# A change to a kernel

A Trainium2 kernel in raw Bass. Each change is traced through the code before it is run; then its result is given, and at the end why.

## The inputs

From the reference program:

~~~python
D_MODEL = 1024
BATCH = 1
SEQ = 256
DEPTH = 2
F32 = jnp.float32
CHUNK = 64
N_EVEN = (DEPTH + 1) // 2
N_ODD = DEPTH // 2
NORM_EPS = 1e-6
A_Q_HEADS = 8
A_KV_HEADS = 2
A_GROUP = A_Q_HEADS // A_KV_HEADS
A_HEAD_DIM = D_MODEL // 16
A_WINDOW = 128
A_WINDOW_CHUNKS = A_WINDOW // CHUNK
B_HEADS = 4
B_DK = D_MODEL // 8
B_DV = D_MODEL // 8
C_HEADS = 8
C_DK = D_MODEL // 16
C_DV = D_MODEL // 16
C_CONV = 4
D_HEADS = 4
D_DK = D_MODEL // 16
D_DV = D_MODEL // 8
ROPE_BASE = 10000.0
MOE_GROUPS = 4
MOE_EXPERTS_PER_GROUP = 8
MOE_TOP_K = 2
MOE_HIDDEN = D_MODEL // 8
EVEN_SPLITS = (A_Q_HEADS * A_HEAD_DIM, A_KV_HEADS * A_HEAD_DIM, A_KV_HEADS * A_HEAD_DIM,
               B_HEADS * B_DK, B_HEADS * B_DK, B_HEADS * B_DV, B_HEADS * B_DV)
EVEN_IN = sum(EVEN_SPLITS)
EVEN_MIX = A_Q_HEADS * A_HEAD_DIM + B_HEADS * B_DV
C_QKV = C_HEADS * (2 * C_DK + C_DV)
ODD_IN = sum(ODD_SPLITS)
ODD_MIX = C_HEADS * C_DV + D_HEADS * D_DV
~~~

The reference program's inputs, by name, type and shape:

~~~text
x: float32 [1, 256, 1024]
mix_norm: float32 [2, 1024]
moe_norm: float32 [2, 1024]
ev_w_in: float32 [1, 1024, 2816]
ev_w_out: float32 [1, 1024, 1024]
a_q_gain: float32 [1, 64]
a_k_gain: float32 [1, 64]
a_sinks: float32 [1, 8]
b_lb_logits: float32 [3, 512]
b_out_gain: float32 [1, 128]
od_w_in: float32 [1, 1024, 3600]
od_w_out: float32 [1, 1024, 1024]
c_conv_w: float32 [1, 4, 1536]
c_a_log: float32 [1, 8]
c_dt_bias: float32 [1, 8]
c_out_gain: float32 [1, 64]
d_out_gain: float32 [1, 4, 128]
d_out_bias: float32 [1, 4, 128]
moe_w_rg: float32 [2, 1024, 4]
moe_b_rg: float32 [2, 4]
moe_w_re: float32 [2, 1024, 32]
moe_b_re: float32 [2, 32]
moe_w_gate: float32 [2, 4, 8, 1024, 128]
moe_w_up: float32 [2, 4, 8, 1024, 128]
moe_w_down: float32 [2, 4, 8, 128, 1024]
~~~

## The kernel

This version passes the check below. Parts that the changes do not touch are left out, as marked.

~~~python
from contextlib import ExitStack
import numpy as np
import concourse.bass as bass
from concourse import mybir
F32 = mybir.dt.float32
F32R = mybir.dt.float32r
U8 = mybir.dt.uint8
ALU = mybir.AluOpType
ACT = mybir.ActivationFunctionType
AX = mybir.AxisListType.X
P = 128
T = 256
NT = T // P
D = 1024
KT = D // P
CH = 64
# ... lines 17 to 19 left out
G, E = 4, 8
SLOTS = 4
SLOT = 3 * D
UNITS = 6
UNIT = D
C_ID, C_TRIU, C_SLOW, C_STRIU, C_ONES, C_NEG, C_IOTA = (i * P for i in range(7))
# ... lines 26 to 36 left out
QUADS = 8
# ... lines 38 to 40 left out
NTD_SLOT = 1
# ... lines 42 to 84 left out
LOGITS = (4, 6)
def program(nc, x, mix_norm, moe_norm, ev_w_in, ev_w_out, a_q_gain, a_k_gain, a_sinks, b_lb_logits,
# ... lines 87 to 90 left out
    with ctx:
# ... lines 92 to 108 left out
        X = sb("X", [P, NT, D])
        CT = sb("CT", [P, C_END])
        MK = sb("MK", [P, len(LEVELS), P], U8)
        MKC = sb("MKC", [P, 6, CH], U8)
# ... lines 113 to 126 left out
        RB = BC[:, 88:160].rearrange("p (l n) -> p l n", l=2)
        ident = CT[:, C_ID:C_ID + P]
# ... lines 129 to 142 left out
        HTL = m.take("HTL", [P, KT, T], F32R)
# ... lines 144 to 174 left out
        SL = m.take("SL", [P, 12, T])
# ... lines 176 to 185 left out
        XC = at("XC", [P, 2, 8, 64], ht + 4096)
        QC = at("QC", [P, 2, 8, 64], ht + 12288)
        YC = at("YC", [P, 8, NT, 64], gb)
        NTD = at("NTD", [P, 8, 384], base + NTD_SLOT * SLOT * 4)
# ... lines 190 to 211 left out
        SIL = m.take("SIL", [P, 2, P])
        HID = m.take("HID", [P, 2, P])
# ... lines 214 to 217 left out
        PS = ctx.enter_context(nc.psum_tensor("PS", [P, 8, 512], F32))
        sems = {}
        cnt = {}
        def sem(name):
            if name not in sems:
                sems[name] = ctx.enter_context(nc.semaphore(name))
            return sems[name]
        def done(ins, name, n=1):
            ins.then_inc(sem(name), n)
            cnt[name] = cnt.get(name, 0) + n
            return cnt[name]
        def linker(eng, name):
            def link(ins, also=None):
                if also is not None:
                    eng.wait_ge(sem(also), done(ins, also))
                else:
                    eng.wait_ge(sem(name), done(ins, name))
# ... lines 235 to 262 left out
        NORM_BANK = (0, 1, 2, 3, 6, 7, 1, 2)
# ... lines 264 to 464 left out
        def split_hi(act, i, j):
# ... lines 466 to 476 left out
            done(nc.scalar.activation(hi, raw, ACT.Copy, scale=1.0 if gain is None else gain), "unit_hi")
# ... lines 478 to 493 left out
        def product(ps, ah, al, bh, bl, start, stop):
            nc.tensor.matmul(ps, ah, bh, start=start, stop=False)
            nc.tensor.matmul(ps, ah, bl, start=False, stop=False)
            return nc.tensor.matmul(ps, al, bh, start=False, stop=stop)
# ... lines 498 to 538 left out
        MOV, MOF, MSL, MGS, MOG, MRS, MGR = mw(32), mw(2), mw(40), mw(10), mw(64), mw(10), mw(80)
# ... lines 540 to 548 left out
        MSQ, GC = sm(4), sm(2 * KT)
        NH, MS, MSE, RS, MSC = sm(64), sm(2), sm(2), sm(2), sm(6)
# ... lines 551 to 557 left out
        def rsqrt(pool, link, name, out, ss, tmp, scale, n=1, rows=slice(0, P)):
# ... lines 559 to 567 left out
        def _(pool):
# ... lines 569 to 609 left out
            for c in range(2):
                rows = slice(CH * c, CH * c + CH)
                link(nc.gpsimd.tensor_copy(MKC[rows, :, :], MKF[rows, 0:6, rows]), also="mask")
            link(nc.gpsimd.memset(RST[:, :], 1.0))
            done(nc.gpsimd.memset(RST[:, :].rearrange("p (c t) -> p c t", t=CH)[:, :, 0:1], 0.0), "b_rst")
# ... lines 615 to 621 left out
            for L in range(2, 9):
# ... lines 623 to 636 left out
                elif L == 7:
                    v, dv = (a.rearrange("p (n c) -> p n c", c=P) for a in (bf, d))
                    done(nc.gpsimd.tensor_copy(dv[:, :, CH:], v[:, :, CH:]), "b_d")
                    done(nc.gpsimd.tensor_tensor(out=dv[:, :, 0:CH], in0=v[:, :, CH - 1:CH].to_broadcast([P, 8, CH]),
                                                 in1=v[:, :, 0:CH], op=ALU.subtract), "b_d")
                else:
                    v, dv = LB[:, :, :], d.rearrange("p (h t) -> p h t", h=4)
                    sh = [P, 4, CH]
# ... lines 645 to 668 left out
            for c in range(2):
                rows = slice(CH * c, CH * c + CH)
                pool.wait_ge(sem("hT_ps"), 20)
                link(nc.gpsimd.tensor_copy(YC[rows, :, :, :].rearrange("p h i t -> p (h i) t"),
                                           bc(ident[rows, rows], 1, [CH, 16, CH])), also="c_yi")
# ... lines 674 to 695 left out
            for i in range(NT):
                link(nc.gpsimd.memset(UT[CH:P, 2 * i, :, 0:CH], 0.0), also="c_uz")
# ... lines 698 to 700 left out
            for g in range(2):
                hs = slice(4 * g, 4 * g + 4)
                pool.wait_ge(sem(f"c_Y{g}"), 5)
                link(nc.gpsimd.tensor_copy(UT[CH:P, 0::2, hs, CH:P], YC[CH:P, hs, :, :].rearrange("p h i t -> p i h t")), also="c_ys")
# ... lines 705 to 712 left out
        def _(act):
# ... lines 714 to 726 left out
            def norm_hi(layer, kb):
                for k in (2 * kb, 2 * kb + 1):
                    act.wait_ge(sem("hT_ps"), 12 * layer + k + 1)
                    done(nc.scalar.activation(HTH[:, k, :], PS[:, NORM_BANK[k], 0:T], ACT.Copy,
                                              scale=GC[:, KT * layer + k:KT * layer + k + 1]), "hT_hi")
            def lhs_hi(n, pieces):
                for at, kb, bank in pieces:
                    act.wait_ge(sem("hT_ps"), 12 * (n // 2) + 8 + at + 1)
                    done(nc.scalar.activation(HTH[:, 2 * kb:2 * kb + 2, :], PS[:, bank, :].rearrange("p (k t) -> p k t", k=2),
                                              ACT.Copy), "hT_hi")
            def evacuate(layer, c):
                kind, c0, w = CHUNKS[layer][c]
                o = outs_before[layer, "in", c]
                for n in range(NT if kind == "tok" else w // P):
                    chunk_done(act, layer, "in", c)
                    ps = PS[:, bank_of(layer, "in", c, n), :]
                    if kind == "tok":
                        dst = (TM[:, n, c0 - 1536:c0 - 1536 + w] if layer else
                               TA[:, n, c0:c0 + w] if c0 < 768 else TB[:, n, c0 - 1792:c0 - 1792 + w])
                        done(nc.scalar.activation(dst, ps[:, 0:w], ACT.Copy), "proj_ev")
                    elif layer:
                        act.wait_ge(sem("c_pad"), 1)
                        done(nc.scalar.activation(CB[:, 3 * c + n, 3:3 + T], ps[:, 0:T], ACT.Copy), "proj_ev")
                    else:
                        blk = (c0 - 768) // P + n
                        if blk < 4:
                            nc.scalar.activation(TQ[:, blk, :], ps[:, 0:T], ACT.Tanh, scale=0.5)
                            done(nc.scalar.activation(QR[:, blk, :], ps[:, 0:T], ACT.Copy), "proj_ev")
                        else:
                            done(nc.scalar.activation(TF[:, blk - 4, :], ps[:, 0:T], ACT.Tanh, scale=0.5), "proj_ev")
# ... lines 757 to 776 left out
            def router_input(l):
                def transposed(b):
                    act.wait_ge(sem("m_T"), 4 * l + b + 1)
                    done(nc.scalar.activation(HTF[:, 2 * b:2 * b + 2, :],
                                              PS[:, ROUTER_T[l] + b % 2, :].rearrange("p (k t) -> p k t", k=2),
                                              ACT.Copy), "m_ht")
# ... lines 783 to 788 left out
                def gather_hi(c):
                    _, c0, w = OUT_CHUNKS[c]
                    done(nc.scalar.activation(HH[:, :, :].rearrange("p i (k q) -> p i k q", k=KT)[:, :, :, c0 // KT:(c0 + w) // KT],
                                              X[:, :, c0:c0 + w].rearrange("p i (q k) -> p i k q", k=KT), ACT.Copy), "m_hh")
# ... lines 793 to 802 left out
            def moe(l):
# ... lines 804 to 806 left out
                def gathered(g):
                    w = T if g < G else SPILL
                    for u in range(5):
# ... lines 810 to 812 left out
                        if u < 4:
                            nc.scalar.activation(GT[:, g % 2, 2 * u, 0:w], src[:, 0:w], ACT.Copy,
                                                 scale=GP[:, l, 2 * u:2 * u + 1])
                            done(nc.scalar.activation(GT[:, g % 2, 2 * u + 1, 0:w], src[:, T:T + w], ACT.Copy,
                                                      scale=GP[:, l, 2 * u + 1:2 * u + 2]), "g_ev")
                        else:
                            dst = PTR[:, 2 * g:2 * g + 2, :].rearrange("p q t -> p (q t)") if g < G else PTRS[:, :]
                            done(nc.scalar.activation(dst, src[:, 0:2 * w], ACT.Copy), "g_ev")
# ... lines 821 to 828 left out
                def hidden_T(t):
                    act.wait_ge(sem("hid_T"), PARTS * l + t + 1)
                    o = P * (t % 2)
                    done(nc.scalar.activation(HIDT[:, t % 2, :], PS[:, 1, o:o + P], ACT.Copy), "hid_c")
                def y_hi(t):
                    act.wait_ge(sem("comb"), 4 * (PARTS * l + t))
                    for b in range(2):
                        act.wait_ge(sem("dn"), downs(l, ORDER[t]) - (1 - b) * (4 if ORDER[t] < QUADS else 1))
                        done(nc.scalar.activation(YH[:, 512 * b:512 * b + 512], PS[:, 2 + b, :], ACT.Copy), "y_hi")
# ... lines 838 to 847 left out
            def overflow(l):
                act.wait_ge(sem("m_ovi"), l + 1)
                over = act.value_load(OVI[0:1, l, 0:1], min_val=0, max_val=1)
                with act.If(over > 0):
                    with act.Fori(0, G * E) as e:
                        act.wait_ge(sem(f"ov{l}_pe"), 3 * e + 1)
                        for i in range(NT):
                            ins = nc.scalar.activation(SIL[:, i, :], PS[:, 0, T * i:T * i + P], ACT.Silu, scale=RS[:, i:i + 1])
                        done(ins, f"ov{l}_act")
                        act.wait_ge(sem(f"ov{l}_pe"), 3 * e + 2)
                        done(nc.scalar.activation(HIDT[:, :, :], PS[:, 1, 0:T].rearrange("p (i n) -> p i n", i=2), ACT.Copy),
# ... lines 859 to 861 left out
            def layer0_early(c):
                if c == 2:
                    act.wait_ge(sem("pt_ps"), 2)
                    done(nc.scalar.activation(PT[:, 0:80], PS[:, 7, 0:80], ACT.Copy), "pt")
# ... lines 866 to 869 left out
            act.wait_ge(sem("pt"), done(nc.scalar.activation(GC, PS[:, 7, 0:2 * KT], ACT.Copy), "pt"))
# ... lines 871 to 894 left out
            def q_rows(n):
                act.wait_ge(sem("a_T"), n + 1)
                done(nc.scalar.activation(QT[:, 2 * n:2 * n + 2, :], PS[:, 4 + n, :].rearrange("p (a t) -> p a t", a=2),
                                          ACT.Copy, scale=PT[:, 60:61]), "a_QT")
            def k_rows():
                act.wait_ge(sem("a_T"), 3)
                done(nc.scalar.activation(KTT[:, :, :], PS[:, 4, :].rearrange("p (a t) -> p a t", a=2), ACT.Copy,
                                          scale=PT[:, 61:62]), "a_QT")
            def swapped_values():
                act.wait_ge(sem("proj_ev"), outs_before[0, "in", 5])
                done(nc.scalar.activation(VS[0:64, :], TA[0:64, 1, 640:768], ACT.Copy), "a_vs")
                done(nc.scalar.activation(VS[64:128, :], TA[64:128, 0, 640:768], ACT.Copy), "a_vs")
# ... lines 907 to 914 left out
            def probs_T(i):
                act.wait_ge(sem("a_PT"), 2 * i + 2)
                b = (4, 2)[i]
                done(nc.scalar.activation(PTS[:, i, :, :], PS[:, b:b + 2, :].rearrange("p a (h t) -> p (a h) t", t=P), ACT.Copy),
                     "a_PTS")
            def own_state():
                act.wait_ge(sem("b_cp"), 7)
                act.wait_ge(sem("b_mm"), 8)
                done(nc.scalar.activation(AT[0:64, :, :, CH:].rearrange("p i h t -> p (i h) t"),
                                          PS[0:64, 7, :].rearrange("p (n t) -> p n t", n=8), ACT.Copy), "b_off")
            def first_state():
                act.wait_ge(sem("b_mm"), 9)
                done(nc.scalar.activation(AXB[:, :, :], PS[:, 6, :].rearrange("p (h t) -> p h t", h=4), ACT.Copy), "b_off")
# ... lines 928 to 977 left out
            out_splits(4)
            lhs_hi(1, A_PIECES)
            squares(0)
            squares(1)
            output_gate()
            out_splits(5, 6, 7)
            lhs_hi(1, B_PIECES)
            out_splits(8, 9, 10, 11)
            router_input(0)
            if stop == 1:
                return
            moe(0)
            if stop == 2:
                return
            first_split(1)
            norm(2)
            def conv_tanh(c):
                act.wait_ge(sem("c_conv"), 3 * c + 3)
                done(nc.scalar.activation(CB[:, 3 * c:3 * c + 3, 0:T], SL[:, 3 * c:3 * c + 3, :], ACT.Tanh, scale=0.5), "c_tanh")
            def layer1_early(c):
                if 2 <= c < 6:
                    conv_tanh(c - 2)
                if c == 6:
                    act.wait_ge(sem("c_xa"), 3)
                    link(nc.scalar.activation(XE, XB_, ACT.Exp, scale=-1.0))
                    done(nc.scalar.activation(EA, ALOG, ACT.Exp), "c_sp")
                    done(nc.scalar.activation(XE, XE, ACT.Ln, bias=1.0), "c_sp")
                    act.wait_ge(sem("c_silu"), 3)
                    done(nc.scalar.activation(SQC[:, :, :], SL[:, 0:8, :], ACT.Square), "c_sqc")
                if c == 7:
                    act.wait_ge(sem("sumsq"), 4)
                    done(nc.scalar.activation(LNK.rearrange("p (i n) -> p i n", i=2),
                                              CSS.rearrange("p (i n) -> p i n", i=2)[:, :, 8:16], ACT.Ln), "c_lnk")
                if c == 9:
                    act.wait_ge(sem("c_ga"), 5)
                    done(nc.scalar.activation(GA[:, :, :], GA[:, :, :], ACT.Exp), "c_gexp")
            def layer1_middle(c, j):
                if (c, j) == (8, 1):
                    for b in range(2):
                        act.wait_ge(sem("d_T"), b + 1)
                        done(nc.scalar.activation(QTD[:, 2 * b:2 * b + 2, :], PS[:, 6 + b, :].rearrange("p (a t) -> p a t", a=2),
                                                  ACT.Copy), "d_QT")
            in_projection(1, len(CHUNKS[1]), layer1_early, layer1_middle)
            evacuate(1, len(CHUNKS[1]) - 1)
# ... lines 1022 to 1035 stand in the diff
                if L == 6:
                    ins = nc.scalar.activation(to[CH:P], ps[CH:P], ACT.Copy)
                else:
                    h = 2 ** L
                    both = to.rearrange("p (q a c) -> p q a c", a=2, c=h)
                    src = ps[:, 0:256].rearrange("p (q c) -> p q c", c=h)
                    if L == 1:
                        ins = nc.scalar.activation(both, bc(src, 2, [P, 256 // h, 2, h]), ACT.Copy)
                    else:
                        ins = nc.scalar.activation(both[:, :, 0, :], src, ACT.Copy)
                done(ins, f"c_Qs{g}")
            def solved(i, g, n):
                act.wait_ge(sem("c_U"), n)
                o = 256 * i
                done(nc.scalar.activation(U[:, i, 4 * g:4 * g + 4, :],
                                          PS[:, 2 * i + g, o:o + 256].rearrange("p (h n) -> p h n", h=4), ACT.Copy), "c_Us")
# ... lines 1052 to 1066 stand in the diff
                    for g in range(2):
                        hs = slice(4 * g, 4 * g + 4)
                        act.wait_ge(sem(f"c_Y{g}"), 5)
                        done(nc.scalar.activation(UT[0:CH, 0::2, hs, 0:CH], YC[0:CH, hs, :, :].rearrange("p h i t -> p i h t"),
                                                  ACT.Copy), "c_ul")
                if L == 2:
                    act.wait_ge(sem("d_xc"), 1)
                    done(nc.scalar.activation(SQD[:, :, :], QRD[:, :, :, :].rearrange("p i h n -> p i (h n)"), ACT.Square), "d_sq")
            act.wait_ge(sem("d_mix"), 1)
            act.wait_ge(sem("d_O"), 2)
            out_split(1, 0)
            solved(0, 0, 1)
            solved(0, 1, 2)
            lhs_hi(3, D_PIECES)
            out_split(1, 1)
            squares(0, 0, 1)
            solved(1, 0, 3)
            squares(1, 0, 2)
            out_split(1, 2)
            solved(1, 1, 4)
            squares(0, 1, 3)
            out_split(1, 3)
            squares(1, 1, 4)
            lhs_hi(3, C_PIECES[0:1])
            out_split(1, 4)
            out_split(1, 5)
            lhs_hi(3, C_PIECES[1:2])
            for n in range(6, 12):
                out_split(1, n)
            router_input(1)
            if stop == 3:
                return
            moe(1)
        @block.vector
        def _(dve):
            link = linker(dve, "dve_step")
            def tt(out, a, b, op):
                return nc.vector.tensor_tensor(out=out, in0=a, in1=b, op=op)
            def ts(out, a, s1, op0, s2=None, op1=None):
                if op1 is None:
                    return nc.vector.tensor_scalar(out=out, in0=a, scalar1=s1, scalar2=None, op0=op0)
                return nc.vector.tensor_scalar(out=out, in0=a, scalar1=s1, scalar2=s2, op0=op0, op1=op1)
            def stt(out, a, s, b, op0, op1):
                return nc.vector.scalar_tensor_tensor(out=out, in0=a, scalar=s, in1=b, op0=op0, op1=op1)
            def total(out, a, op=ALU.add):
                return nc.vector.tensor_reduce(out=out, in_=a, axis=AX, op=op)
            MUL, ADD, SUB = ALU.mult, ALU.add, ALU.subtract
            def norm(n):
                if n == 0:
                    dve.wait_ge(sem("gain_in"), 32)
                for i in range(NT):
                    dve.wait_ge(sem("rs"), n + i + 1)
                    done(ts(DGR[:, i, :], ident, RS[:, i:i + 1], MUL), "dg")
            def norm_lo(layer, kb):
                for k in (2 * kb, 2 * kb + 1):
                    dve.wait_ge(sem("hT_hi"), 12 * layer + k + 1)
                    ins = stt(HTL[:, k, :], PS[:, NORM_BANK[k], 0:T], GC[:, KT * layer + k:KT * layer + k + 1],
                              HTH[:, k, :].bitcast(F32), MUL, SUB)
                done(ins, "hT_lo")
# ... lines 1126 to 1143 left out
            def out_add(layer, c):
                _, c0, w = OUT_CHUNKS[c]
                for n in range(NT):
                    chunk_done(dve, layer, "out", c)
                    ins = tt(X[:, n, c0:c0 + w], PS[:, bank_of(layer, "out", c, n), 0:w], X[:, n, c0:c0 + w], ADD)
                    done(ins, "proj_ev")
# ... lines 1150 to 1161 left out
            def moe(l):
                def ranks(vals, n, k, low, most, out):
# ... lines 1164 to 1167 left out
                    link(stt(fb, fa, 0.0, bc(CT[:, low:low + k * k], 1, [P, n, k * k]), ALU.is_equal, MUL))
# ... lines 1169 to 1179 left out
                for i in range(NT):
                    ins = stt(lg[:, i, :], PS[:, LOGITS[l] + i, 0:G + G * E], RS[:, i:i + 1], RB[:, l, :], MUL, ADD)
                link(ins)
# ... lines 1183 to 1239 left out
                def gate_slots(g):
                    dve.wait_ge(sem("m_gg"), (G + 1) * l + NTH[g] + 1)
                    if g < G:
                        ps = PS[:, 1, 256 + 10 * g:266 + 10 * g].rearrange("p (q j) -> p q j", q=2)
                        blk = MSL[:, 0:8].rearrange("p (q j) -> p q j", q=2)
                        nc.vector.tensor_copy(MRS[:, 2 * g:2 * g + 2].unsqueeze(2), ps[:, :, 4:5])
                        link(tt(blk, ps[:, :, 0:4], bc(CT[:, C_BLK:C_BLK + 4], 1, [P, 2, 4]), MUL))
                        done(total(MGS[:, 2 * g:2 * g + 2], blk), "m_gs")
                    else:
                        ps = PS[:, 1, 300:340].rearrange("p (q j) -> p q j", q=QUADS)
                        nc.vector.tensor_copy(MRS[:, QUADS:PARTS], ps[:, 0, 4:5])
                        link(tt(MSL[:, 0:32].rearrange("p (q j) -> p q j", q=QUADS), ps[:, :, 0:4],
# ... lines 1252 to 1282 left out
            def overflow(l):
                dve.wait_ge(sem("m_ovi"), l + 1)
                over = dve.value_load(OVI[0:1, l, 0:1], min_val=0, max_val=1)
                with dve.If(over > 0):
# ... lines 1287 to 1295 left out
                    with dve.Fori(0, G * E) as e:
# ... lines 1297 to 1301 left out
                        for i in range(NT):
                            ins = stt(HID[:, i, :], SIL[:, i, :], MOG[:, G * E * i:G * E * (i + 1)][:, bass.ds(e, 1)],
                                      PS[:, 0, T * i + P:T * i + T], MUL, MUL)
                        done(ins, f"ov{l}_dve")
                        dve.wait_ge(sem(f"ov{l}_pe"), 3 * e + 3)
                        for i in range(NT):
                            for b in range(2):
                                xs = X[:, i, 512 * b:512 * b + 512]
                                ins = tt(xs, PS[:, 2 + 2 * i + b, :], xs, ADD)
                        done(ins, f"ov{l}_dve")
# ... lines 1312 to 1360 left out
            def diagonal():
                dve.wait_ge(sem("b_mm"), 1)
                done(tt(at8, PS[:, 4:6, :].rearrange("p i (h t) -> p (i h) t", h=4), bc(ident, 1, [P, 8, P]), MUL), "b_cp")
# ... lines 1364 to 1480 left out
            def conv(c):
                dve.wait_ge(sem("proj_ev"), outs_before[1, "in", c] + 3)
                for tap in range(4):
                    for b in range(3 * c, 3 * c + 3):
                        w = PT[:, tap * 12 + b:tap * 12 + b + 1]
                        src = CB[:, b, tap:tap + T]
                        if tap == 0:
                            ins = ts(SL[:, b, :], src, w, MUL)
                        else:
                            ins = stt(SL[:, b, :], src, w, SL[:, b, :], MUL, ADD)
                        if tap == 3:
                            done(ins, "c_conv")
                        elif b == 3 * c + 2:
                            link(ins)
# ... lines 1495 to 1503 left out
            def layer1_small(c):
# ... lines 1505 to 1516 left out
                    dve.wait_ge(sem("c_st"), 1)
                    done(ts(CSS, PS[:, 7, 0:32], 4 * EPS, ADD), "sumsq")
                    dve.wait_ge(sem("sumsq"), 4)
                    link(ts(EPSR.rearrange("p (i n) -> p i n", i=2), CSS.rearrange("p (i n) -> p i n", i=2)[:, :, 0:8],
                            256 * EPS, MUL))
                    dve.wait_ge(sem("c_lnk"), 1)
                    link(tt(SPL.rearrange("p (i h) -> p i h", i=2), XE.rearrange("p (i m h) -> p i m h", i=2, m=2)[:, :, 1, :],
                            LNK.rearrange("p (i h) -> p i h", i=2), ADD))
                    dve.wait_ge(sem("c_b"), 1)
                    link(tt(BCOL[:, 0:16], PS[:, 6, 0:16], SPL, ADD), also="c_rb")
                    link(tt(BCOL[:, 16:24], PS[:, 6, 16:24], SPL[:, 0:8], SUB), also="c_rb")
                if c == 8:
                    dve.wait_ge(sem("c_row"), 1)
                    rows = [PS[:, 4 + 2 * i:6 + 2 * i, :].rearrange("p a (h t) -> p (a h) t", t=P) for i in range(2)]
                    tri = [GA[:, :, 0:P], GA[:, :, 2 * P:3 * P]]
                    for i in range(NT):
                        link(tt(tri[i], rows[i], bc(BCOL[:, 8 * i:8 * i + 8], 2, [P, 8, P]), SUB), also="c_ga")
                    done(tt(GA[:, :, P:2 * P], rows[1], bc(BCOL[:, 16:24], 2, [P, 8, P]), ADD), "c_ga")
                    for i in range(NT):
                        done(tt(tri[i], tri[i], bc(CT[:, C_NEG:C_NEG + P], 1, [P, 8, P]), ADD), "c_ga")
            in_projection(1, len(CHUNKS[1]), lambda c: (layer1_early(c), layer1_small(c)))
            def negated(g):
                dve.wait_ge(sem("c_kk"), g + 1)
                if g:
                    done(stt(NTD[:, 6:8, :], PS[:, 2:4, 0:384], -1.0, GA[:, 6:8, :], MUL, MUL), "c_nt")
                    done(stt(NTD[:, 4:6, :], PS[:, 4:6, 0:384], -1.0, GA[:, 4:6, :], MUL, MUL), "c_nt")
                else:
                    done(stt(NTD[:, 0:4, :], PS[:, 4:8, 0:384], -1.0, GA[:, 0:4, :], MUL, MUL), "c_nt")
                dve.wait_ge(sem("c_nt"), 2 * g + 1)
                hs = slice(4 * g, 4 * g + 4)
                for c in range(2):
                    rows = slice(CH * c, CH * c + CH)
                    src = NTD[rows, hs, :].rearrange("p h (a t) -> p h a t", t=CH)[:, :, c::4, :]
                    done(nc.vector.copy_predicated(YC[rows, hs, :, :],
                                                   MKC[rows, 0, :].unsqueeze(1).unsqueeze(1).to_broadcast([CH, 4, 2, CH]), src), "c_ones")
            def inverse_level(g, L):
                dve.wait_ge(sem(f"c_Z{g}"), L)
                hs = slice(4 * g, 4 * g + 4)
                if L < 6:
                    c = 2 ** (L + 1)
                    sh = [P, 8, CH // c, c // 2]
                    to = YC[:, hs, :, :].rearrange("p h i (m c) -> p (h i) m c", c=c)[:, :, :, c // 2:]
                    m1 = MKC[:, L, :].rearrange("p (m c) -> p m c", c=c)[:, :, c // 2:]
                    z = PS[:, 4 + g, 0:256].rearrange("p (n m c) -> p n m c", n=8, c=c // 2)
                    done(nc.vector.copy_predicated(to, m1.unsqueeze(1).to_broadcast(sh), z), f"c_Y{g}")
# ... lines 1562 to 1567 stand in the diff
                hs = slice(2 * r, 2 * r + 2)
                done(tt(ATD[:, hs, 0:T], PS[:, 6:8, 0:T], dec[:, hs, :], MUL), "d_at")
                done(tt(ATD[:, hs, T:384], PS[:, 6:8, T:384], dec[:, hs, 0:P], MUL), "d_at")
            def query_scores(r):
                dve.wait_ge(sem("c_qkp"), r + 1)
                hs = slice(2 * r, 2 * r + 2)
                done(tt(GA[:, hs, :], PS[:, 6:8, 0:384], GA[:, hs, :], MUL), "c_at")
            def residue(g, n):
                dve.wait_ge(sem("c_R"), n)
                hs = slice(4 * g, 4 * g + 4)
                done(tt(R1[:, hs, :], PS[:, 2 + g, 0:256].rearrange("p (h n) -> p h n", h=4), VB[:, 1, hs, :], ADD), "c_R1")
            def norm_sum(i, g, n):
                dve.wait_ge(sem("c_osq"), n)
                c4 = COS_[:, 8 * g + 4 * i:8 * g + 4 * i + 4]
                link(total(c4, sc[:, i, 256 * g:256 * g + 256].rearrange("p (h n) -> p h n", n=64)))
                done(stt(c4, c4, 1.0 / 64, EPSR[:, 8 * i + 4 * g:8 * i + 4 * g + 4], MUL, ADD), "sumsq")
            def gated(i, g, n):
                dve.wait_ge(sem("root"), 5 + n)
                cs = slice(256 * g, 256 * g + 256)
                c4 = COS_[:, 8 * g + 4 * i:8 * g + 4 * i + 4]
                link(tt(sc[:, i, cs].rearrange("p (h n) -> p h n", n=64), out_ps(i, g).rearrange("p (h n) -> p h n", n=64),
                        bc(c4, 2, [P, 4, 64]), MUL))
                done(tt(TM[:, i, cs], sc[:, i, cs], SG[:, i, cs], MUL), "mix")
            o8 = PS[:, 6:8, :].rearrange("p i (h n) -> p (i h) n", n=P)
            xc8 = QRD[:, :, :, :].rearrange("p i h n -> p (i h n)").rearrange("p (a n) -> p a n", n=P)
            xc2 = QRD[:, :, :, :].rearrange("p i h n -> p i (h n)")
            tg = TMP[:, :, :, :].rearrange("p i h n -> p i (h n)")
            dve.wait_ge(sem("c_gexp"), 1)
            dve.wait_ge(sem("unit_lo"), slot_units[slot_of[1, "in", len(CHUNKS[1]) - 1]])
# ... lines 1597 to 1615 stand in the diff
                done(tt(VB[:, i, :, :], PS[:, 6 + i, :].rearrange("p (h n) -> p h n", h=8),
                        bc(SVC[:, 8 * i:8 * i + 8], 2, [P, 8, 64]), MUL), "c_vb")
# ... lines 1618 to 1631 stand in the diff
            inverse_level(0, 5)
            inverse_level(1, 5)
            done(tt(TM[:, :, 1552:2064], xc2, tg, MUL), "d_mix")
            query_scores(2)
            inverse_level(0, 6)
            inverse_level(1, 6)
            query_scores(3)
            out_split(1, 0)
            lhs_lo(3, D_PIECES)
            residue(0, 1)
            out_split(1, 1)
            residue(1, 2)
            norm_sum(0, 0, 1)
            norm_sum(1, 0, 2)
            gated(0, 0, 1)
            out_split(1, 2)
            gated(1, 0, 2)
            norm_sum(0, 1, 3)
            out_split(1, 3)
            lhs_lo(3, C_PIECES[0:1])
            norm_sum(1, 1, 4)
            gated(0, 1, 3)
            gated(1, 1, 4)
            out_split(1, 4)
            out_split(1, 5)
            lhs_lo(3, C_PIECES[1:2])
            out_split(1, 6)
            out_split(1, 7)
            out_split(1, 8)
            out_split(1, 9)
            out_add(1, 0)
            out_split(1, 10)
            out_split(1, 11)
            out_add(1, 1)
            out_finish(1)
            if stop == 3:
                return
            moe(1)
        @block.tensor
        def _(pe):
            mm = nc.tensor.matmul
            def transposes(b, dst_src, name):
                for dst, src in dst_src:
                    last = nc.tensor.transpose(dst, src, ident)
                done(last, name)
            def lhs(src, ready, pieces):
                for i in range(NT):
                    ready(i)
                    for _, kb, bank in pieces:
                        for kk in range(2):
                            at = kk * T + i * P
                            last = nc.tensor.transpose(PS[:, bank, at:at + P], src(i, 2 * kb + kk), ident)
                        if i:
                            done(last, "hT_ps")
            def parameters(c):
                if c == 1:
                    pe.wait_ge(sem("ct_in"), 16)
                    pe.wait_ge(sem("par_in"), 16 * N_PAR)
                    done(nc.tensor.transpose(PS[:, 7, 0:80], ROWS[0:80, :], ident[0:80, 0:80]), "pt_ps")
# ... lines 1691 to 1699 left out
            def warm(n):
                for _ in range(n):
                    mm(PS[:, 6, 0:128], ident, ident, start=True, stop=True)
# ... lines 1703 to 1720 left out
            def router_T(l, ks):
                for k in ks:
# ... lines 1723 to 1725 left out
                    for i in range(NT):
                        o = (k % 2) * T + i * P
                        last = nc.tensor.transpose(PS[:, ROUTER_T[l] + b % 2, o:o + P], X[:, i, k * P:(k + 1) * P], ident)
                    if k % 2:
                        done(last, "m_T")
            def moe(l):
# ... lines 1732 to 1743 left out
                for _ in range(3):
                    mm(PS[:, 0, :], ident, CT[:, C_DEC:C_DEC + 512], start=True, stop=True)
# ... lines 1746 to 1752 left out
                mm(PS[:, 0, 0:256], ident, CT[:, C_DEC:C_DEC + 256], start=True, stop=True)
                def gather(g):
# ... lines 1755 to 1757 left out
                    for u in range(5):
# ... lines 1759 to 1768 left out
                        else:
                            for qq in range(w // P):
                                for i in range(NT):
                                    last = nc.tensor.transpose(bank[:, qq * T + i * P:qq * T + (i + 1) * P],
                                                               pf[:, i, qq * P:(qq + 1) * P].bitcast(F32), ident)
# ... lines 1774 to 1805 left out
                def hidden_T(t):
# ... lines 1807 to 1810 left out
                    done(nc.tensor.transpose(PS[:, 1, P * (t % 2):P * (t % 2) + P], HID[:, t % 2, :], ident), "hid_T")
# ... lines 1812 to 1839 left out
                for t in range(PARTS):
# ... lines 1841 to 1843 left out
                    if t + 1 == PARTS - 1:
                        pe.wait_ge(sem("g_ev"), 5 * (G + 1) * (l + 1))
                        for _ in range(2):
                            mm(PS[:, 6, :], ident, CT[:, C_DEC:C_DEC + 512], start=True, stop=True)
# ... lines 1848 to 1877 left out
            done(nc.tensor.transpose(PS[:, 7, 0:2 * KT], GR[0:2 * KT, :], ident[0:2 * KT, 0:2 * KT]), "pt_ps")
# ... lines 1879 to 1892 left out
            def b_level(L):
# ... lines 1894 to 1897 left out
                for i in range(NT):
                    for h in range(4):
                        fr = m[:, h * T + i * P:h * T + (i + 1) * P]
                        n = 4 * i + h
                        last = mm(PS[:, 6 + L % 2, CH * n:CH * (n + 1)].rearrange("p (m c) -> p m c", c=c // 2),
# ... lines 1903 to 1905 left out
            def own_state():
                pe.wait_ge(sem("b_ml"), 7)
                pe.wait_ge(sem("b_cp"), 6)
                for i in range(NT):
                    for h in range(4):
                        o = h * T + i * P
                        last = mm(PS[0:64, 7, (4 * i + h) * CH:(4 * i + h + 1) * CH], ML[:, 1, o:o + CH], ML[:, 1, o + CH:o + P],
# ... lines 1913 to 1932 left out
            def scores(i):
# ... lines 1934 to 1937 left out
                for a in range(4):
                    for par, half in ((0, 0), (1, 1), (0, 1), (1, 0)):
                        r = slice(64 * par, 64 * par + 64)
                        c = 2 * i + half
                        q = QT[r, a, c * CH:(c + 1) * CH]
                        ps = PS[64 * half:64 * half + 64, b + par, a * P:(a + 1) * P]
                        g = (2 * a + par) // 4
                        if half:
                            last = mm(ps, q, KTT[r, g, (c - 1) * CH:(c + 1) * CH], start=True, stop=True)
                        else:
                            mm(ps[:, 0:CH], q, KTT[r, g, c * CH:(c + 1) * CH], start=True, stop=True)
                            if c:
                                last = mm(ps[:, CH:], q, KTT[r, g, (c - 1) * CH:c * CH], start=True, stop=True)
                            else:
                                last = mm(ps[:, CH:], CT[r, C_ONES:C_ONES + CH], CT[r, C_NEG:C_NEG + 1].to_broadcast([CH, CH]),
# ... lines 1953 to 1958 left out
            def attention_T():
# ... lines 1960 to 1962 left out
                for g in range(2):
                    out4 = PS[:, g, :].rearrange("p (a t) -> p a t", a=2)
                    for i in range(NT):
                        for half in range(2):
                            v = VS if (i, half) == (1, 0) else TA[:, i, 640:768]
                            ts = slice((2 * i + half) * CH, (2 * i + half + 1) * CH)
                            for par in range(2):
                                n = 4 * par + 2 * g
                                last = mm(out4[64 * par:64 * par + 64, :, ts], v[:, g * 64:(g + 1) * 64],
                                          PTS[:, i, n:n + 2, half * CH:(half + 1) * CH], start=True, stop=True)
# ... lines 1973 to 2076 left out
                if c == 8:
                    pe.wait_ge(sem("c_ga"), 3)
                    pe.wait_ge(sem("c_silu"), 4)
                    key_scores(0)
            in_projection(1, len(CHUNKS[1]), layer1_small)
            def retention_scores(r):
                if r:
                    pe.wait_ge(sem("d_at"), 2 * r)
                for h in (2 * r, 2 * r + 1):
                    rows = slice(64 * (h % 2), 64 * (h % 2) + 64)
                    k, q = QTD[rows, 2 + h // 2, :], QTD[rows, h // 2, :]
                    mm(PS[:, 6 + h % 2, 0:T], k[:, 0:P], q, start=True, stop=True)
                    last = mm(PS[:, 6 + h % 2, T:384], k[:, P:T], q[:, P:T], start=True, stop=True)
                done(last, "d_S")
            def retention_out():
                pe.wait_ge(sem("d_at"), 4)
                for i in range(NT):
                    for h in range(4):
                        hs, vs = slice(h * P, (h + 1) * P), slice(1040 + h * P, 1040 + (h + 1) * P)
                        last = mm(PS[:, 6 + i, hs], ATD[:, h, 256 * i:256 * i + P], TM[:, i, vs], start=True, stop=i == 0)
                        if i:
                            last = mm(PS[:, 6 + i, hs], ATD[:, h, P:2 * P], TM[:, 0, vs], start=False, stop=True)
                    done(last, "d_O")
            def values_T():
                pe.wait_ge(sem("d_xc"), 1)
                for i in range(NT):
                    for j in range(4):
                        last = nc.tensor.transpose(PS[:, 6 + i, j * P:(j + 1) * P], SL[:, 8 + j, i * P:(i + 1) * P], ident)
                done(last, "c_vt")
            def query_scores(r):
                if r == 0:
                    pe.wait_ge(sem("c_vb"), 2)
                else:
                    pe.wait_ge(sem("c_at"), r)
                for h in (2 * r, 2 * r + 1):
                    rows = slice(64 * (h % 2), 64 * (h % 2) + 64)
                    k, q = SL[rows, 4 + h // 2, :], SL[rows, h // 2, :]
                    mm(PS[:, 6 + h % 2, 0:T], k[:, 0:P], q, start=True, stop=True)
                    last = mm(PS[:, 6 + h % 2, T:384], k[:, P:T], q[:, P:T], start=True, stop=True)
                done(last, "c_qkp")
            low, high = halves = [slice(0, CH), slice(CH, P)]
            def group(g):
                return [(i, h, 2 * (h % 4) + i) for h in range(4 * g, 4 * g + 4) for i in range(NT)]
            def split_blocks(a, L):
# ... lines 2121 to 2147 stand in the diff
                done(last, f"c_Q{g}")
            def inverse_Z(g, L):
                pe.wait_ge(sem(f"c_Qs{g}"), L)
                for i, h, n in group(g):
                    if L < 6:
                        for rows in halves:
                            last = mm(half_blocks(4 + g, n, rows, L), QC[rows, g, n, :],
                                      split_blocks(YC[rows, h, i, :], L)[:, :, 2 ** L:], start=True, stop=True)
                    else:
                        last = mm(PS[low, 4 + g, CH * n:CH * n + CH], QC[high, g, n, :], YC[high, h, i, :], start=True, stop=True)
                done(last, f"c_Z{g}")
            def solved(i, g, rhs):
                for h in range(4 * g, 4 * g + 4):
                    hs = slice(256 * i + (h % 4) * 64, 256 * i + (h % 4) * 64 + 64)
                    last = mm(PS[:, 2 * i + g, hs], UT[:, 2 * i, h, :], rhs[:, h, :], start=True, stop=True)
                done(last, "c_U")
            def first_rows(g):
                pe.wait_ge(sem("c_uz"), 2)
                pe.wait_ge(sem("c_ul"), g + 1)
                pe.wait_ge(sem("c_ys"), g + 1)
                pe.wait_ge(sem(f"c_Y{g}"), 6)
                solved(0, g, VB[:, 0, :, :])
            def residue(g, n):
                pe.wait_ge(sem("c_Us"), n)
                for h in range(4 * g, 4 * g + 4):
                    last = mm(PS[:, 2 + g, (h % 4) * 64:(h % 4) * 64 + 64], NTD[:, h, P:2 * P], U[:, 0, h, :], start=True, stop=True)
                done(last, "c_R")
            def second_rows(g):
                pe.wait_ge(sem("c_R1"), g + 1)
                solved(1, g, R1[:, :, :])
            def outputs(i, g, n):
                pe.wait_ge(sem("c_Us"), n)
                pe.wait_ge(sem("c_at"), 2 * g + 2)
                for h in range(4 * g, 4 * g + 4):
                    o = out_ps(i, g)[:, (h % 4) * 64:(h % 4) * 64 + 64]
                    last = mm(o, GA[:, h, P * i:P * i + P], U[:, 0, h, :], start=True, stop=i == 0)
                    if i:
                        last = mm(o, GA[:, h, 2 * P:], U[:, 1, h, :], start=False, stop=True)
                done(last, "c_O")
            def mixed(i, k):
                return TM[:, i, k * P:(k + 1) * P] if k < 4 else TM[:, i, 1552 + (k - 4) * P:1552 + (k - 3) * P]
            pe.wait_ge(sem("c_nt"), 1)
            retention_scores(0)
            pe.wait_ge(sem("proj_ev"), proj_total[1])
            key_scores(1)
# ... lines 2193 to 2200 stand in the diff
                    retention_out()
                inverse_Z(0, L)
                inverse_Z(1, L)
                if L == 2:
                    values_T()
                if L >= 3:
                    query_scores(L - 3)
            first_rows(0)
            first_rows(1)
            pe.wait_ge(sem("c_at"), 4)
            lhs(mixed, lambda i: pe.wait_ge(sem("d_mix"), 1), D_PIECES)
            residue(0, 1)
            outputs(0, 0, 1)
            residue(1, 2)
            second_rows(0)
            outputs(1, 0, 3)
            pe.wait_ge(sem("hT_lo"), 14)
            out_units(1, (0,))
            outputs(0, 1, 2)
            second_rows(1)
            out_units(1, (1,))
            outputs(1, 1, 4)
            lhs(mixed, lambda i: pe.wait_ge(sem("mix"), 3 + i), C_PIECES[0:1])
            pe.wait_ge(sem("hT_lo"), 15)
            out_units(1, (2, 3, 4))
            lhs(mixed, lambda i: pe.wait_ge(sem("mix"), 5 + i), C_PIECES[1:2])
            out_units(1, (5,))
            pe.wait_ge(sem("hT_lo"), 16)
            out_units(1, (6, 7))
            pe.wait_ge(sem("proj_ev"), outs_before[1, "out", 1])
            router_T(1, (0, 1, 2))
            out_units(1, (8, 9, 10, 11))
            pe.wait_ge(sem("proj_ev"), outs_before[1, "out", 2])
            router_T(1, (3, 4, 5))
            if stop == 3:
                return
            moe(1)
INPUTS = ["x", "mix_norm", "moe_norm", "ev_w_in", "ev_w_out", "a_q_gain", "a_k_gain", "a_sinks", "b_lb_logits",
          "b_out_gain", "od_w_in", "od_w_out", "c_conv_w", "c_a_log", "c_dt_bias", "c_out_gain", "d_out_gain",
          "d_out_bias", "moe_w_rg", "moe_b_rg", "moe_w_re", "moe_b_re", "moe_w_gate", "moe_w_up", "moe_w_down"]
STOP = 4
def kernel(**inputs):
    import concourse.bacc as bacc
    from concourse.bass_utils import run_bass_kernel_spmd
# ... lines 2245 to 2253 left out
~~~

## The check

Each version is built for the chip and then run in the instruction-level simulator with its race detector on. The run must end, and the outputs must be finite and agree with the reference within bounds. A version can fail by a data race, a semaphore race, a deadlock, NaN or inf, wrong values, a read of memory that it has not written, or a refusal by the build. The simulator fills memory that was never written with NaN and refuses most reads of bytes that still belong to an earlier tile. The race detector takes semaphore waits and drains, with what follows from them, as order. Queue order serves between TensorE's matmuls and transposes, except in the row-tile case below; on another engine it does not order a compute instruction's write after an earlier compute instruction's read, whatever the distance. It also counts as data races, when nothing orders them, two engines on one PSUM bank and 32-partition quadrant, reads included; two matmuls from different row tiles of one tiling mode into one bank and quadrant; and two Pool instructions in which different Q7 cores both read or both write the same 16 partitions, the cores being counted from each operand's start partition. A wait on an engine's compute instruction covers its earlier compute instructions. Most reads of SBUF or PSUM bytes last written under another tensor's name are refused, padding included.

## Change 1, to the kernel above

~~~diff
--- before.py
+++ after.py
@@ -1022,14 +1022,10 @@
             act.wait_ge(sem("proj_ev"), proj_total[1])
             chunk_done(act, 1, "in", len(CHUNKS[1]) - 1)
             act.wait_ge(sem("hT_lo"), 12)
-            def inverse_X(g, L):
-                act.wait_ge(sem(f"c_T{g}"), L)
-                to, ps = (a.rearrange("p n t -> p (n t)") for a in (XC[:, g], PS[:, g:g + 1, :]))
-                if L < 6:
-                    ins = nc.scalar.activation(to[:, 0:256], ps[:, 0:256], ACT.Copy)
-                else:
-                    ins = nc.scalar.activation(to[0:CH], ps[0:CH], ACT.Copy)
-                done(ins, f"c_X{g}")
+            def inverse_X(g):
+                act.wait_ge(sem(f"c_T{g}"), 1)
+                to, ps = (a.rearrange("p n t -> p (n t)") for a in (XC[0:CH, g], PS[0:CH, g:g + 1, :]))
+                done(nc.scalar.activation(to, ps, ACT.Copy), f"c_X{g}")
             def inverse_Q(g, L):
                 act.wait_ge(sem(f"c_Q{g}"), L)
                 to, ps = (a.rearrange("p n t -> p (n t)") for a in (QC[:, g], PS[:, 2 + g:3 + g, :]))
@@ -1052,15 +1048,14 @@
             def squares(i, g, n):
                 act.wait_ge(sem("c_O"), n)
                 done(nc.scalar.activation(sc[:, i, 256 * g:256 * g + 256], out_ps(i, g), ACT.Square), "c_osq")
-            inverse_X(0, 1)
-            inverse_X(1, 1)
             inverse_Q(0, 1)
             inverse_Q(1, 1)
             done(nc.scalar.activation(SG[:, :, :], TM[:, :, 0:512], ACT.Silu), "gate_t")
             done(nc.scalar.activation(TMP[:, :, :, :].rearrange("p i h n -> p i (h n)"), TM[:, :, 1552:2064], ACT.Silu), "gate_t")
             for L in range(2, 7):
-                inverse_X(0, L)
-                inverse_X(1, L)
+                if L == 6:
+                    inverse_X(0)
+                    inverse_X(1)
                 inverse_Q(0, L)
                 inverse_Q(1, L)
                 if L == 6:
@@ -1562,6 +1557,13 @@
                 else:
                     z = PS[0:CH, 4 + g, :].rearrange("p (h i t) -> p i h t", h=4, i=2)
                     done(nc.vector.tensor_copy(UT[0:CH, 0::2, hs, CH:P], z), f"c_Y{g}")
+            def inverse_T(g, L):
+                if L == 1:
+                    dve.wait_ge(sem("c_ones"), 2 * g + 2)
+                else:
+                    dve.wait_ge(sem(f"c_Y{g}"), L - 1)
+                done(nc.vector.transpose(XC[:, g, :, :].rearrange("p n t -> p (n t)"),
+                                         YC[:, 4 * g:4 * g + 4, :, :].rearrange("p h i t -> p (h i t)")), f"c_X{g}")
             dec = CT[:, C_DEC:C_DEC + 4 * T].rearrange("p (h t) -> p h t", h=4)
             def retention_scores(r):
                 dve.wait_ge(sem("d_S"), r + 1)
@@ -1597,19 +1599,25 @@
             dve.wait_ge(sem("c_yi"), 2)
             dve.wait_ge(sem("mask"), 3)
             negated(0)
+            inverse_T(0, 1)
             dve.wait_ge(sem("proj_ev"), proj_total[1])
             chunk_done(dve, 1, "in", len(CHUNKS[1]) - 1)
             retention_scores(0)
             negated(1)
+            inverse_T(1, 1)
             retention_scores(1)
             inverse_level(0, 1)
+            inverse_T(0, 2)
             inverse_level(1, 1)
+            inverse_T(1, 2)
             dve.wait_ge(sem("d_O"), 2)
             link(total(DMU, o8))
             link(ts(DMU, DMU, 1.0 / P, MUL))
             done(tt(xc8, o8, bc(DMU, 2, [P, 8, P]), SUB), "d_xc")
             inverse_level(0, 2)
+            inverse_T(0, 3)
             inverse_level(1, 2)
+            inverse_T(1, 3)
             dve.wait_ge(sem("root"), 4)
             dve.wait_ge(sem("c_vt"), 1)
             for i in range(NT):
@@ -1618,14 +1626,18 @@
             dve.wait_ge(sem("d_sq"), 1)
             done(total(DSS, SQD[:, :, :].rearrange("p i (h n) -> p (i h) n", n=P)), "sumsq")
             inverse_level(0, 3)
+            inverse_T(0, 4)
             inverse_level(1, 3)
+            inverse_T(1, 4)
             query_scores(0)
             dve.wait_ge(sem("root"), 5)
             link(tt(xc8, xc8, bc(DRS, 2, [P, 8, P]), MUL))
             dve.wait_ge(sem("dg_in"), 32)
             link(tt(xc2, xc2, bc(DG[:, :], 1, [P, 2, 512]), MUL))
             inverse_level(0, 4)
+            inverse_T(0, 5)
             inverse_level(1, 4)
+            inverse_T(1, 5)
             query_scores(1)
             link(tt(xc2, xc2, bc(DB[:, :], 1, [P, 2, 512]), ADD))
             dve.wait_ge(sem("gate_t"), 2)
@@ -2121,27 +2133,18 @@
                 return a.rearrange("p (m c) -> p m c", c=2 ** (L + 1))
             def half_blocks(b, n, rows, L):
                 return PS[rows, b, 32 * n:32 * n + 32].rearrange("p (m c) -> p m c", c=2 ** L)
-            def inverse_T(g, L):
-                if L == 1:
-                    pe.wait_ge(sem("c_ones"), 2 * g + 2)
-                else:
-                    pe.wait_ge(sem(f"c_Y{g}"), L - 1)
+            def inverse_last_T(g):
+                pe.wait_ge(sem(f"c_Y{g}"), 5)
                 for i, h, n in group(g):
-                    if L < 6:
-                        for rows in halves:
-                            last = mm(half_blocks(g, n, rows, L), YC[rows, h, i, :],
-                                      split_blocks(ident[rows, rows], L)[:, :, 0:2 ** L], start=True, stop=True)
-                    else:
-                        last = mm(PS[low, g, CH * n:CH * n + CH], YC[low, h, i, :], ident[low, low], start=True, stop=True)
+                    last = mm(PS[low, g, CH * n:CH * n + CH], YC[low, h, i, :], ident[low, low], start=True, stop=True)
                 done(last, f"c_T{g}")
             def inverse_Q(g, L):
                 pe.wait_ge(sem(f"c_X{g}"), L)
-                xc = XC[:, g].rearrange("p n t -> p (n t)")
                 for i, h, n in group(g):
                     if L < 6:
                         for c, rows in enumerate(halves):
-                            last = mm(PS[rows, 2 + g, 32 * n:32 * n + 32], NTD[rows, h, 256 * i + CH * c:256 * i + CH * c + CH],
-                                      xc[rows, 32 * n:32 * n + 32], start=True, stop=True)
+                            last = mm(half_blocks(2 + g, n, rows, L), NTD[rows, h, 256 * i + CH * c:256 * i + CH * c + CH],
+                                      split_blocks(XC[rows, g, n, :], L)[:, :, 0:2 ** L], start=True, stop=True)
                     else:
                         last = mm(PS[high, 2 + g, CH * n:CH * n + CH], NTD[low, h, 256 * i + CH:256 * i + P], XC[low, g, n, :],
                                   start=True, stop=True)
@@ -2193,8 +2196,9 @@
             retention_scores(1)
             pe.wait_ge(sem("c_nt"), 3)
             for L in range(1, 7):
-                inverse_T(0, L)
-                inverse_T(1, L)
+                if L == 6:
+                    inverse_last_T(0)
+                    inverse_last_T(1)
                 inverse_Q(0, L)
                 inverse_Q(1, L)
                 if L == 1:
~~~

### Trace

1. Hunks in the diff's order.
 - ACT `inverse_X(g)` shrinks to one level-6 copy, PS bank g rows 0:64 to XC, which waits `c_T{g}` at 1 and increments `c_X{g}`.
 - The ACT calls: `inverse_X` at L=1..5 is gone, and the L==6 pair stays.
 - DVE gains `inverse_T(g, L)`, a Vector transpose of YC heads 4g..4g+3 into `XC[:, g]`, incrementing `c_X{g}`.
 - The DVE sequence has ten new calls, the first straight after `negated(0)`.
 - PE `inverse_last_T(g)` replaces `inverse_T`. `inverse_Q` reads XC through `split_blocks` and writes banks 2 and 3 through `half_blocks`.
 - The PE loop transposes only at L==6.

2. Does a Vector transpose give the X that was used before? It transposes each 32x32 block separately and never the whole 128x128, as the Trainium skill's VectorE page says. The old code made `YC.T` restricted to the first-half columns of each 2^(L+1) group. Before level L, YC is block diagonal with blocks of 2^L. At L=1 the blocks are 2x2, at L=3 8x8, and at L=5 32x32, so every nonzero lies in a diagonal 32x32 block. The off-diagonal blocks come from Pool's `bc(ident[rows, rows], ...)` and are zero, since `copy_predicated` touches masked elements only. A blockwise transpose in place therefore equals the full one for L=1..5. At L=6 the 32-wide off-diagonal block is filled, and that level goes to PE. The values agree.

3. Do the indices agree? The source `YC[:, 4g:4g+4]` is 4*2*64 = 512 contiguous elements in order (h, i, t). The destination `XC[:, g]` is 8*64 = 512 in order n, with n = 2*(h%4)+i. These match. In `inverse_Q` at L=1, `split_blocks` gives m = 16 and c = 4, and taking 0:2 makes 32 columns; `half_blocks` gives m = 16, c = 2. At L=3 both are 4x8, and at L=5 both are 1x32. ACT's `ps[:, 0:256]` still sees 8*32 columns. Both DVE operands are fp32 SBUF on 128 partitions, 512 wide, whole 32-blocks. The Trainium skill does not say anything that bars this dtype.

4. `c_X{g}` now has two engines incrementing it: DVE five times, then ACT once. Could ACT's count stand in for one of DVE's? ACT waits `c_T{g}` at 1. PE gives that after `pe.wait_ge(sem(f"c_Y{g}"), 5)`, and the fifth `c_Y{g}` comes from `inverse_level(g, 5)`, after `inverse_T(g, 5)` in DVE's stream. That level itself waits `c_Z{g}` at 5, behind `c_X{g}` at 5. The sixth increment is ordered after the fifth, so each PE wait at L has one meaning.

5. Hazards on YC and XC in the loop. `inverse_T(g, L)` reads YC after its own `c_Y{g}` wait at L-1, or `c_ones` at 2g+2 for L=1 (2, then 4, matching two increments per `negated`). Next `inverse_level(g, L)` overwrites YC. DVE queue order does not cover that write after a read, but its wait on `c_Z{g}` at L follows `c_Q`, which follows `c_X{g}` at L, the transpose's completion. Rewriting XC at L+1 follows `c_Z{g}` at L, a PE instruction after `inverse_Q(g, L)`. ACT's level-6 write follows `c_T{g}`, a PE instruction after `inverse_Q(g, 5)`. All are closed inside the loop.

6. PSUM. Banks 0 and 1 are now written only by `inverse_last_T`, after PE's `proj_ev` wait at `proj_total[1]`. ACT reads rows 0:64 after `c_T{g}`. `solved(0, g, ...)` writes banks 0 and 1 only after `c_Y{g}` at 6, which lies behind that read through `c_X{g}`, `c_Q{g}`, `c_Qs{g}` and `c_Z{g}`. Banks 2 and 3 keep their chain, with `c_nt` at 3 awaited before the loop.

7. Now the first write of XC. Which bytes are they? `XC = at("XC", [P, 2, 8, 64], ht + 4096)` is 4096 bytes from ht+4096, and QC lies at `ht + 12288`. HTL is [P, 8, 256] at 4 bytes, 8192 bytes, and HTH is indexed by the same k and T. The 8192 between XC and QC equals one such buffer, so XC appears to lie over the second half of HTH and QC over the second half of HTL. The line that sets `ht` is left out. HTH and HTL are the left operands of layer 1's input projection, which PE reads until its last chunk.

8. What kept XC off those bytes before? ACT was the writer, after `act.wait_ge(sem("proj_ev"), proj_total[1])`, `chunk_done(act, 1, "in", len(CHUNKS[1]) - 1)` and `act.wait_ge(sem("hT_lo"), 12)`. These say that the last projection chunk is complete. The new writer is DVE, and `inverse_T(0, 1)` stands between `negated(0)` and DVE's own `proj_ev` wait and `chunk_done(dve, 1, "in", ...)`.

9. Does some earlier DVE wait imply that the last chunk is done? The candidates, in order:
 - `c_gexp` at 1 comes from ACT's `layer1_early` at c == 9, inside the loop, before `evacuate(1, len(CHUNKS[1]) - 1)`. It also shows that there are at least ten chunks.
 - `unit_lo` at the last chunk's count tells that its weights are split, which precedes the matmuls that use them.
 - `c_yi` and `mask` are Pool setup.
 - `c_kk` at 1 comes from PE's `key_scores(0)`, issued in `layer1_small` at c == 8. Chunk 9 and any later one are issued after it on PE, so this wait covers nothing of them.
 - `c_nt` and `c_ones` are DVE's own.
None covers the matmuls of the last chunk.

10. So after `c_kk` reaches 1, PE may be streaming chunk 9 with HTH k=4..7 as operand while DVE writes `XC[:, 0]`, the first 2048 bytes of that half. Nothing in the other direction holds PE: its wait on `c_nt` at 1 comes after `in_projection` ends. The engines run freely against each other unless a semaphore stands between them. The two accesses are unordered, a write against a read in SBUF. `inverse_T(1, 1)` does come after the `proj_ev` and `chunk_done` waits and is safe; only group 0's first transpose is exposed.

11. Weighing. Block shapes, counts, the shared semaphore and the PSUM reuse hold. The early XC write over the projection's operand lacks the waits that the old writer had. An overwritten operand could also give wrong values, but the race detector would name the unordered pair whatever the timing. The remaining doubt is the unseen definition of `ht`, though the dropped ACT waits fit an overlay on HTH. The forecast is a data race between DVE's `inverse_T(0, 1)` and PE's last layer-1 input-projection matmuls.

Verdict before the run: it fails with a data race (chance of passing: 9 in 100).

### Result

The version failed with a data race.

~~~text
RaceCondition: Single-core race (core 0)
WRITE(XC_100) without proper synchronization with prior op READ(HTH_64) which is PE instruction #2063, but this WRITE is only synchronized with PE instructions through #2037.
Prior Instruction I-5492 :  PE Matmult out=[dt.float32@PS_set:[[4096, 128], [1, 144]]] in=[dt.float32r@WL_51_set+4096:[[6144, 128], [1, 144]], dt.float32r@HTH_64_set+1024:[[2048, 128], [1, 128]]] start_tensor_calc=False stop_tensor_calc=False tile_size=(128, 128) tile_position=(0, 0) 
Current Instruction I-2519 : DVE StreamTranspose wait:S[c_ones]>=2 out=[dt.float32@XC_100_set:[[1024, 128], [1, 512]]] in=[dt.float32@YC_102_set:[[1024, 128], [1, 512]]]  update:S[c_X0]++1
~~~

## Trying a fix

Step 10 found it: DVE's `inverse_T(0, 1)` (`c_X0`) writes XC_100 while PE #2063 reads HTH_64 at element 1024, which is k=4; DVE is synchronized only through #2037. The transpose needs the old writer's three waits before it. `inverse_T(1, 1)` already follows `chunk_done`.

~~~diff
--- before.py
+++ after.py
@@ -1600,7 +1600,8 @@
             dve.wait_ge(sem("mask"), 3)
             negated(0)
-            inverse_T(0, 1)
             dve.wait_ge(sem("proj_ev"), proj_total[1])
             chunk_done(dve, 1, "in", len(CHUNKS[1]) - 1)
+            dve.wait_ge(sem("hT_lo"), 12)
+            inverse_T(0, 1)
             retention_scores(0)
             negated(1)
~~~

`chunk_done` puts PE's last reads of HTH before the transpose, and `hT_lo` at 12 covers DVE's own reads in `norm_lo`. Twelve is reached before `lhs_lo(3, D_PIECES)` raises the count towards 14, so no deadlock arises. PE's projection and `retention_scores(0)` need nothing from `c_X0`, so the move adds no cycle. What remains is a second fault hidden behind the first, such as a refused transpose form or an overlay set on left-out lines; passing is likely. Chance of passing: 86 in 100.

The patched version passed the check.

The run confirms that the race is gone, in the simulator and not on a chip. The patch cures the fault and gives up only the first transpose's overlap with the projection's end. In "Needs the old writer's three waits", `hT_lo`, whose count rests on left-out lines, is likely surplus. The lines of `chunk_done` and the value of `proj_total[1]` are left out too; the pass supports the reading that the moved transpose comes after the projection's reads of HTH. "PE's last reads of HTH" are the projection's last; `lhs_hi(3, ...)` refills HTH for later matmuls.

## Why change 1 failed

The deciding rule is the checker's: between engines, order comes from semaphore waits and drains, with what follows from them. In the passing kernel ACT made this write, after its own `proj_ev`, `chunk_done` and `hT_lo` waits. A run on a chip could also give wrong values (not run): the Trainium skill's architecture page says that engines run in parallel unless a semaphore stands between them.

The trace in hindsight. The forecast was right. Steps 9 and 10 decided it: no DVE wait before `inverse_T(0, 1)` covers the last projection matmuls.

Step 6 is false in "now written only by `inverse_last_T`": `solved(0, g, ...)` also writes banks 0 and 1, as the same step goes on to say, and the order given there holds. Step 11 is wrong in "the dropped ACT waits": the diff keeps ACT's three waits as context lines, and only the write of XC moved to an engine that had not met them.

Step 7's overlay was inferred, with `ht` left out; the message confirms it for XC over HTH, while QC over HTL stays inferred. Step 9's placing of `key_scores(0)` before the last chunk's matmuls rested on the left-out `in_projection`; the message supports it by showing DVE synchronized with PE short of the conflicting matmul. The patched version's pass bears out, for the simulator, what steps 2 to 6 conclude on block shapes, counts and the shared `c_X{g}`.

To carry over. When a write into an overlaid buffer moves to another engine, list the waits that the old writer held for the buffer's former contents, and check that the new engine has met them, or waits from which the same order follows, before its first write, not merely later in its stream.
